# A change to a kernel

A Trainium2 kernel in raw Bass. Each change is traced through the code before it is run; then its result is given, and at the end why.

## The inputs

From the reference program:

~~~python
D_MODEL = 1024
BATCH = 1
SEQ = 1024
DEPTH = 2
HEAD_DIM = 64
N_HEADS_A = 8
N_HEADS_B = 8
W_A = N_HEADS_A * HEAD_DIM
W_B = N_HEADS_B * HEAD_DIM
DILATED_PAIRS = ((128, 1), (512, 4), (2048, 16))
DSW_BLOCK = 64
GRID_W = 64
NA_ROWS = 8
NA_COLS = 16
NA_COL_BLOCK = 16
NA_COL_REGION = NA_COL_BLOCK + NA_COLS
N_HEADS_C = D_MODEL // (2 * HEAD_DIM)
DIFF_BLOCK = 128
D_FF = -(-8 * D_MODEL // (3 * 256)) * 256
RMS_EPS = 1e-6
SUBLN_EPS = 1e-5
kernel_name = "hybrid_dilated_natten_diffattn_encoder"
_drawn_inputs = setup_inputs
def setup_inputs(seed: int = 0) -> dict:
    key = jax.random.key(seed)
    ks = jax.random.split(key, 24)
    f32 = jnp.float32
    def w(k, shape, fan_in):
        return jax.random.normal(k, shape, f32) * fan_in ** -0.5
    def gain(k, n):
        return 1.0 + 0.02 * jax.random.normal(k, (n,), f32)
    D = D_MODEL
    WC = N_HEADS_C * 2 * HEAD_DIM
    return {
        "x": jax.random.normal(ks[0], (BATCH, SEQ, D), f32),
        "a0_norm": gain(ks[1], D),
        "a0_w_in": w(ks[2], (D, 3 * W_A + 3 * W_B), D),
        "a0_w_out": w(ks[3], (W_A + W_B, D), W_A + W_B),
        "a0_rpb": 0.1 * jax.random.normal(ks[4], (N_HEADS_B, 2 * NA_ROWS - 1, 2 * NA_COLS - 1), f32),
        "f0_norm": gain(ks[5], D),
        "f0_w_gate": w(ks[6], (D, D_FF), D),
        "f0_w_up": w(ks[7], (D, D_FF), D),
        "f0_w_down": w(ks[8], (D_FF, D), D_FF),
        "a1_norm": gain(ks[9], D),
        "a1_w_qkv": w(ks[10], (D, 3 * WC), D),
        "a1_w_out": w(ks[11], (WC, D), WC),
        "a1_lam_q1": 0.1 * jax.random.normal(ks[12], (HEAD_DIM,), f32),
        "a1_lam_k1": 0.1 * jax.random.normal(ks[13], (HEAD_DIM,), f32),
        "a1_lam_q2": 0.1 * jax.random.normal(ks[14], (HEAD_DIM,), f32),
        "a1_lam_k2": 0.1 * jax.random.normal(ks[15], (HEAD_DIM,), f32),
        "a1_subln": gain(ks[16], 2 * HEAD_DIM),
        "f1_norm": gain(ks[17], D),
        "f1_w_gate": w(ks[18], (D, D_FF), D),
        "f1_w_up": w(ks[19], (D, D_FF), D),
        "f1_w_down": w(ks[20], (D_FF, D), D_FF),
        "final_norm": gain(ks[21], D),
    }
def setup_inputs(seed=0):
    import zlib
    import numpy as np
    out = dict(_drawn_inputs(seed))
    spreads = {}
    factors = {'a0_norm': 5.161,
     'a0_rpb': 4.173,
     'f0_norm': 2.894,
     'a1_norm': 3.099,
     'a1_lam_q2': 200.0,
     'a1_subln': 26.054,
     'f1_norm': 14.59,
     'final_norm': 20.719}
    for name, (base, spread) in spreads.items():
        noise = np.random.default_rng([zlib.crc32(name.encode()), seed]).standard_normal(out[name].shape)
        drawn = base * np.exp(spread * noise) if base else spread * noise
        out[name] = __import__('jax').numpy.asarray(drawn.astype(out[name].dtype))
    for name, factor in factors.items():
        out[name] = (out[name] * factor).astype(out[name].dtype)
    return out
~~~

## The kernel

This version passes the check below. Parts that the changes do not touch are left out, as marked.

~~~python
import math
import numpy as np
import concourse.bass as bass
from concourse import mybir
D = 1024
T = 1024
KC = D // 128
DH = 64
F = 2816
FT = F // 128
NP = 8
NQ = T // 128
# ... lines 13 to 15 left out
GRID, ROWS, COLS = 64, 8, 16
BIG = 1e30
BIAS_W = T + (NQ - 1) * 128
EDGE_ROWS, MID_ROWS = 14, 10
TAB_B = (EDGE_ROWS + MID_ROWS) * GRID
PROJ = 3 * NP
W_ATTN = [0, PROJ + KC + 2 * FT]
# ... lines 23 to 25 left out
def key_tiles(kind, n):
    if kind != "B":
        return 0, NQ
    lo = max(0, min(2 * n - ROWS // 2, 2 * NQ - ROWS))
    hi = max(0, min(2 * n + 1 - ROWS // 2, 2 * NQ - ROWS)) + ROWS
    return lo // 2, (hi + 1) // 2 - lo // 2
def bias_start(kind, n):
    if kind != "B":
        return 128 * (NQ - 1 - n)
    first = 2 * key_tiles("B", n)[0] - 2 * n
# ... lines 36 to 38 left out
def build(nc, x_in, wstrips, wdown, gains, subln, lams, ali_a, ali_c, tab_b, out):
# ... lines 40 to 42 left out
    def sb(name, shape, dt=f32):
        size = int(np.prod(shape[1:])) * 4
        t = nc.alloc_sbuf_tensor_at(name, shape, dt, offset=place[0])
        place[0] += -(-size // 32) * 32
        return t
    HH = sb("HH", [128, KC, T], f32r)
    HL = sb("HL", [128, KC, T], f32r)
    RSTD = sb("RSTD", [128, T])
    WS = sb("WS", [128, 2, 2, 1024], f32r)
    WR = sb("WR", [128, 2, 512])
    IDENT = sb("IDENT", [128, 128])
    ONES = sb("ONES", [128, 128])
    GAIN = sb("GAIN", [128, 5, KC])
# ... lines 56 to 61 stand in the diff
    KS = sb("KS", [128, 2, 2, T], f32r)
    QR = sb("QR", [128, 2, T])
    VS = sb("VS", [128, 2, NQ, 256], f32r)
    BIAS = sb("BIAS", [128, 2, 2, BIAS_W])
    AT = sb("AT", [128, 2, NQ, 2, 256], f32r)
    E0 = sb("E0", [128, T])
    E1 = sb("E1", [128, 2, T])
# ... lines 69 to 71 left out
    X = sb("X", [128, KC, T])
    SQ = sb("SQ", [128, 2, T])
    ACC = sb("ACC", [128, T])
# ... lines 75 to 78 left out
    YL = sb("YL", [128, 2, T])
# ... lines 80 to 89 left out
    AL = sb("AL", [128, T], f32r)
    y_dram = nc.dram_tensor("y_scratch", [KC, 128, T], f32, kind="Internal").ap()
    x_dram = nc.dram_tensor("x_scratch", [128, KC, T], f32, kind="Internal").ap()
    PS = nc.alloc_psum_tensor("PS", [128, 8, 512], f32)
    S_BANK, T_BANK, PV_BANK, FILL_BANK = (0, 2), 4, 6, 7
# ... lines 95 to 111 stand in the diff
    def unit(P, n, m, kind):
        return 8 * P + 2 * (n // 2) + m if kind != "C" else 64 + 4 * (P - 8) + n // 2
    def t_count(P, n, m, kind):
        return 16 * P + 2 * n + m + 1 if kind != "C" else 128 + 8 * (P - 8) + n + 1
    def iterations(eng, body, head, layer):
# ... lines 117 to 124 left out
        else:
            head(8, 0, "C")
            with eng.Fori(0, 3) as i:
                for par in range(2):
# ... lines 129 to 140 stand in the diff
        def raw(w):
            for x in range(2):
                if not (isinstance(w, int) and w == 0):
                    e.wait_ge(S["w_lo"], 2 * w + x - 1)
                e.dma_start(WR[:, x, :], wstrips[w, x]).then_inc(S[f"raw_full{x}"], 16)
        def load_x(src):
            for c in range(4):
                e.dma_start(X[:, 2 * c:2 * c + 2, :], src[:, 2 * c:2 * c + 2, :]).then_inc(S[f"x_full{c}"], 16)
        def bias(P, par, kind):
            e.wait_ge(S["ttr_done"], 1 + 16 * (P - 1) if not isinstance(P, int) or P else 1)
            if kind == "C":
                e.dma_start(BIAS[:, par, 0, :], ali_c[P - 8]).then_inc(S[f"bias_full{par}"], 16)
            else:
                src, w = (ali_a, BIAS_W) if kind == "A" else (tab_b, TAB_B)
                pair = P if kind == "A" else P - 4
                e.dma_start(BIAS[:, par, :, 0:w], src[pair]).then_inc(S[f"bias_full{par}"], 16)
        def attention(layer):
            P0 = 8 * layer
# ... lines 159 to 188 left out
        def out_projection(o):
            last = 8 * o + 7
# ... lines 191 to 216 left out
        e.dma_start(SUBG[:, 0:1], subln).then_inc(S["gains_full"], 16)
        for c in range(2):
            e.dma_start(X[:, 2 * c:2 * c + 2, :], x_in[:, 2 * c:2 * c + 2, :]).then_inc(S[f"x_full{c}"], 16)
        for x in range(2):
            e.dma_start(WR[:, x, :], wstrips[0, x]).then_inc(S[f"raw_full{x}"], 16)
        for c in range(2, 4):
            e.dma_start(X[:, 2 * c:2 * c + 2, :], x_in[:, 2 * c:2 * c + 2, :]).then_inc(S[f"x_full{c}"], 16)
        raw(1)
# ... lines 225 to 233 stand in the diff
        for k in range(KC):
            e.wait_ge(S["out_ready"], k + 1)
            e.dma_start(out[:, k, :], X[:, k, :]).then_inc(S["out_full"], 16)
        e.wait_ge(S["out_full"], 16 * KC)
    def pool_program(e):
        e.memset(ONES[:, :], 1.0).then_inc(S["ones_ready"], 1)
        e.memset(IDENT[:, :], 0.0).then_inc(S["ident_ready"], 1)
        e.memset(EPS[:, 0:1], RMS_EPS).then_inc(S["ones_ready"], 1)
        e.memset(EPS[:, 1:2], SUBLN_EPS).then_inc(S["ones_ready"], 1)
# ... lines 243 to 245 left out
        def norm1(P, n, kind):
            k0, nk = key_tiles(kind, n)
# ... lines 248 to 260 left out
    def act_program(e):
        def w_split(w, slot, used=None):
            if used:
                e.wait_ge(S[used[0]], used[1])
            for x in range(2):
                e.wait_ge(S[f"raw_full{x}"], 16 * w + 16)
                e.activation(WS[:, slot, 0, 512 * x:512 * x + 512], WR[:, x, :], ACT.Copy).then_inc(S["w_hi"], 1)
        def prep_chunk(N, j, b):
            if not (isinstance(j, int) and 8 * N + j < 1):
                e.wait_ge(S["sadd"], 8 * N + j - 1)
            e.activation(SQ[:, b, :], X[:, j, :], ACT.Square).then_inc(S["sq_done"], 1)
            if N < 4:
# ... lines 273 to 279 stand in the diff
            q = QR[:, par, 128 * n:128 * n + 128]
            e.activation(XY[0:64, 0, :], q[0:64], ACT.Copy).then_inc(S["xy_act"], 1)
            e.activation(XY[64:128, 1, :], q[64:128], ACT.Copy).then_inc(S["xy_act"], 1)
# ... lines 283 to 299 stand in the diff
                dst = VS[:, par, 4 * vv:4 * vv + 4, 0:128]
                src = PS[:, PV_BANK, :].rearrange("p (k d) -> p k d", k=4)
            else:
                dst = VS[:, par, 4 * vv:4 * vv + 4, :].rearrange("p k (m s d) -> p k m s d", m=2, s=2)[:, :, :, 0, :]
                src = PS[:, PV_BANK, :].rearrange("p (k m d) -> p k m d", k=4, m=2)
            e.activation(dst, src, ACT.Copy).then_inc(S["vhi_done"], 1)
        def hi(P, n, m, kind):
            k0, nk = key_tiles(kind, n)
            b = m if kind != "C" else (n // 2) % 2
            e.wait_ge(S["t_done"], t_count(P, n, m, kind))
            e.wait_ge(S["pv_done"], unit(P, n, m, kind) + 1)
            c = 128 * (n % 2)
            e.activation(AT[:, b, k0:k0 + nk, 0, c:c + 128],
                         banks(T_BANK, 2)[:, 0:128 * nk].rearrange("p (k q) -> p k q", k=nk),
                         ACT.Copy).then_inc(S["hi_done"], 1)
        def y_copy(P, n, m, kind):
# ... lines 316 to 318 left out
            e.activation(YS[0:64, m, :], PS[64:128, PV_BANK, 0:256], ACT.Copy).then_inc(S["y_copy"], 1)
# ... lines 320 to 325 left out
            else:
                e.dma_start(y_dram[P, 64 * m:64 * m + 64, c:c + 256], YS[0:64, m, :]).then_inc(S[f"y_out{m}"], 16)
        def attention(layer):
# ... lines 329 to 339 stand in the diff
                exp(P, 0, 0, kind)
                xy(P, par, 1)
                exp(P, 0, 1, kind)
                if kind == "C":
                    escale(P, 0)
# ... lines 345 to 374 stand in the diff
                            y_dma(P, n, 0, kind)
                        y_dma(P, n, 1 if kind != "C" else 0, kind)
            iterations(e, body, start, layer)
        def out_projection(o):
            for k in range(KC):
                b = k % 2
                e.wait_ge(S[f"yl_full{b}"], 16 * (4 * o + k // 2 + 1))
                if o == 0:
# ... lines 383 to 392 stand in the diff
            N = 2 * o + 1
            e.wait_ge(S["fill_done"], 48 * (o + 1))
            with e.Fori(0, KC // 2) as i:
                for b in range(2):
                    j = 2 * i + b
                    w_split(W_OUT[o] + j + 1, (b + 1) % 2, ("op_done", 1 + 16 * o + 2 * j))
# ... lines 399 to 401 left out
        def ffn(n):
            def body(t, first=False, last=False, final=False):
                TT = FT * n + t
                if not first:
                    e.wait_ge(S["d_full"], 16 * TT)
                    e.wait_ge(S["d_done"], 1 + 16 * (TT - 1))
                    e.activation(DS[:, 0, :], DR[:, :], ACT.Copy).then_inc(S["d_hi"], 1)
                    e.wait_ge(S["prod_done"], TT)
# ... lines 410 to 415 stand in the diff
                        w_split(W_FFN[n] + 2 * t + 2, 0, ("g_done", TT + 1))
            body(0, first=True)
            with e.Fori(1, FT - 1) as t:
                body(t)
            body(FT - 1, final=n == 1)
            body(FT, last=True)
            N = 2 * n + 2
            for j in range(KC):
                e.wait_ge(S["d_free"], 4 + 16 * (FT * (n + 1) - 1) + 2 * j + 2)
# ... lines 425 to 437 left out
        attention(0)
        out_projection(0)
        ffn(0)
# ... lines 441 to 446 stand in the diff
                e.wait_ge(S["w_hi"], 2 * w + x + 1)
                c = 512 * x
                e.tensor_tensor(WS[:, slot, 1, c:c + 512], WR[:, x, :], f(WS[:, slot, 0, c:c + 512]),
                                ALU.subtract).then_inc(S["w_lo"], 1)
        def zero_acc(N):
            if N:
                e.wait_ge(S["ssq_done"], N)
            e.memset(ACC[:, :], 0.0).then_inc(S["acc_zero"], 1)
        def prep_chunk(N, j, b):
            e.wait_ge(S["sq_done"], 8 * N + j + 1)
            e.wait_ge(S["acc_zero"], N + 1)
            if not (isinstance(j, int) and 8 * N + j == 0):
                e.wait_ge(S["sadd"], 8 * N + j)
            e.tensor_tensor(ACC[:, :], ACC[:, :], SQ[:, b, :], ALU.add).then_inc(S["sadd"], 1)
            if N < 4:
                e.wait_ge(S["xhi_done"], 8 * N + j + 1)
                e.scalar_tensor_tensor(out=HL[:, j, :], in0=X[:, j, :], scalar=GAIN[:, N, bass.ds(j, 1)],
# ... lines 464 to 476 stand in the diff
            elif k >= 4:
                e.wait_ge(S["tv_done"], 2 * P + 2)
                e.scalar_tensor_tensor(out=QR[:, par, c:c + 512], in0=ps, scalar=-DH ** -0.5, in1=r,
                                       op0=ALU.mult, op1=ALU.mult).then_inc(S["fill_evac"], 1)
            else:
                e.tensor_tensor(ps, ps, r, ALU.mult).then_inc(S["kmul_done"], 1)
                e.wait_ge(S["khi_done"], 4 * P + 2 * half + 2)
                e.tensor_tensor(KS[64:128, par, 0, c:c + 512], ps[0:64], f(KS[0:64, par, 0, c:c + 512]), ALU.subtract)
                e.tensor_tensor(KS[0:64, par, 1, c:c + 512], ps[64:128], f(KS[64:128, par, 1, c:c + 512]),
                                ALU.subtract).then_inc(S["fill_evac"], 1)
        def vlo(P, par, vv, kind):
            e.wait_ge(S["vhi_done"], 2 * P + vv + 1)
            if kind == "C":
                v = VS[:, par, 4 * vv:4 * vv + 4, :]
                dst, high = v[:, :, 128:256], v[:, :, 0:128]
                src = PS[:, PV_BANK, :].rearrange("p (k d) -> p k d", k=4)
            else:
                v = VS[:, par, 4 * vv:4 * vv + 4, :].rearrange("p k (m s d) -> p k m s d", m=2, s=2)
                dst, high = v[:, :, :, 1, :], v[:, :, :, 0, :]
                src = PS[:, PV_BANK, :].rearrange("p (k m d) -> p k m d", k=4, m=2)
            e.tensor_tensor(dst, src, f(high), ALU.subtract).then_inc(S["vlo_done"], 1)
        def xy(P, par, n):
            e.wait_ge(S["fill_evac"], 6 * P + (5 if n < 4 else 6))
# ... lines 500 to 505 left out
            e.tensor_tensor(XY[64:128, 3, :], q[64:128], f(XY[64:128, 1, :]), ALU.subtract).then_inc(S["xy_dve"], 1)
        def ttr(P, par, n, m, kind):
# ... lines 508 to 514 stand in the diff
                                   scale=1.0, scalar=3e38, op0=ALU.add, op1=ALU.min,
                                   accum_out=ST[:, n % 2, m:m + 1]).then_inc(S["ttr_done"], 1)
        def recip(P, n, m):
            e.wait_ge(S["exp_done"], 16 * P + 2 * n + m + 1)
            e.reciprocal(ST[:, n % 2, 4 + m:5 + m], ST[:, n % 2, 2 + m:3 + m]).then_inc(S["rec_done"], 1)
        def norm0(P, n, kind):
            k0, nk = key_tiles(kind, n)
            e.wait_ge(S["rec_done"], 16 * P + 2 * n + 1)
            e.tensor_scalar(E0[:, 0:128 * nk], E0[:, 0:128 * nk], ST[:, n % 2, 4:5], None,
                            ALU.mult).then_inc(S["p0_ready"], 1)
        def factors(P, n):
            e.wait_ge(S["exp_done"], 16 * P + 2 * n + 2)
            e.reciprocal(ST[:, n % 2, 4:6], ST[:, n % 2, 2:4]).then_inc(S["rec_done"], 1)
            e.wait_ge(S["rec_done"], 128 + 8 * P + n + 1 - 64)
# ... lines 529 to 535 stand in the diff
            b = m if kind != "C" else (n // 2) % 2
            e.wait_ge(S["hi_done"], t_count(P, n, m, kind))
            c = 128 * (n % 2)
            e.tensor_tensor(AT[:, b, k0:k0 + nk, 1, c:c + 128],
                            banks(T_BANK, 2)[:, 0:128 * nk].rearrange("p (k q) -> p k q", k=nk),
                            f(AT[:, b, k0:k0 + nk, 0, c:c + 128]), ALU.subtract).then_inc(S["lo_done"], 1)
        def y_add(P, n, m, kind):
            if kind == "C":
# ... lines 544 to 546 left out
                e.tensor_copy(YS[:, b, :], PS[:, PV_BANK, 0:256]).then_inc(S["y_done"], 1)
# ... lines 548 to 553 left out
        def negate(P, par):
            bias_ready(P, par, "B")
            for m in range(2):
                e.tensor_scalar(BIAS[:, par, m, 0:TAB_B], BIAS[:, par, m, 0:TAB_B], -1.0, None,
                                ALU.mult).then_inc(S["bneg_done"], 1)
        def attention(layer):
            P0, kind = 8 * layer, "AC"[layer]
# ... lines 561 to 589 stand in the diff
                    combine(P, 0)
                else:
                    recip(P, 0, 0)
                    norm0(P, 0, kind)
                    recip(P, 0, 1)
            def body(P, par, kind, nxt, looks):
                w = strip_of(P, layer)
# ... lines 597 to 611 stand in the diff
                        xy(P + 1, 1 - par, n - 6)
# ... lines 613 to 622 stand in the diff
                    if nxt and n in TV_AT:
                        vlo(P + 1, 1 - par, TV_AT[n], kind)
                    if kind == "C" and go:
                        combine(Pn, nn)
# ... lines 627 to 634 left out
                if nxt:
                    evac(P + 1, 1 - par, 5, layer)
            iterations(e, body, start, layer)
        def out_projection(o):
            for k in range(KC):
# ... lines 640 to 648 stand in the diff
            N = 2 * o + 1
            zero_acc(N)
# ... lines 651 to 662 left out
        def ffn(n):
            def body(t, first=False, last=False, final=False):
# ... lines 665 to 677 left out
                for ev in range(16):
                    if not first:
                        e.wait_ge(S["d_done"], 1 + 16 * (TT - 1) + ev + 1)
                        xs = X[:, ev // 2, 512 * (ev % 2):512 * (ev % 2) + 512]
# ... lines 682 to 687 stand in the diff
                        w_split(W_FFN[n] + 2 * t + 2, 0)
            body(0, first=True)
            with e.Fori(1, FT - 1) as t:
# ... lines 691 to 693 left out
            N = 2 * n + 2
# ... lines 695 to 713 left out
        e.sem_inc(S["d_free"], 4)
# ... lines 715 to 719 left out
        out_projection(0)
        ffn(0)
# ... lines 722 to 727 stand in the diff
    def pe_program(e):
        def three(ps, wh, wl, xh, xl, start, stop):
# ... lines 730 to 748 stand in the diff
                    e.wait_ge(S["w_lo"], 2 * w + 1 + g // 12)
                if prep is not None and part == 0:
                    e.wait_ge(S["xlo_done"], 8 * prep + c + 1)
                wt = WS[:, slot, 1 if part == 2 else 0, 128 * c:128 * c + 128]
                xt = (HL if part == 1 else HH)[:, c, 512 * h:512 * h + 512]
                last = e.matmul(ps, wt, xt, start=g == 0, stop=g == 23)
            if b == 24:
                last.then_inc(S["fill_done"], 1)
        fill_par = [0]
        def tv(P, par, vv, kind):
            e.wait_ge(S["fill_evac"], 6 * P + vv + 1)
            for k in range(4):
                c = 512 * vv + 128 * k
                last = e.transpose(PS[:, PV_BANK, 128 * k:128 * k + 128], QR[:, par, c:c + 128], IDENT[:, :])
            last.then_inc(S["tv_done"], 1)
        def qk(P, par, n, kind, fresh=False):
            k0, nk = key_tiles(kind, n)
            e.wait_ge(S["xy_dve"], 8 * P + n + 1)
            for m in range(2):
                e.wait_ge(S["ttr_done"], 1 + 16 * P + (0 if fresh else 2 * n + m - 1))
                for c in range(0, nk, 4):
                    wd = 128 * min(4, nk - c)
                    k = 128 * (k0 + c)
                    ps = PS[:, S_BANK[m] + c // 4, 0:wd]
                    e.matmul(ps, XY[:, m, :], KS[:, par, m, k:k + wd], start=True, stop=False)
                    last = e.matmul(ps, XY[:, 2 + m, :], KS[:, par, m, k:k + wd], start=False, stop=True)
                last.then_inc(S["qk_done"], 1)
        def turn(P, n, m, kind):
# ... lines 777 to 783 stand in the diff
            last.then_inc(S["t_done"], 1)
        def pv(P, par, n, m, kind):
            b = m if kind != "C" else (n // 2) % 2
            u = unit(P, n, m, kind)
            e.wait_ge(S["lo_done"], 1 + t_count(P, n, m, kind))
            e.wait_ge(S["y_done"], 1 + u)
            e.wait_ge(S["vlo_done"], 2 * P + 2)
            a0, na = key_tiles(kind, n - 1)
            b0, nb = key_tiles(kind, n)
            both = list(range(max(a0, b0), min(a0 + na, b0 + nb)))
            tiles = [(k, 0, 256) for k in both]
            tiles += [(k, 0, 128) for k in range(a0, a0 + na) if k not in both]
            tiles += [(k, 128, 256) for k in range(b0, b0 + nb) if k not in both]
            todo = []
            for k, lo_, hi_ in tiles:
                if kind == "C":
                    passes = [(0, 0), (0, 1), (128, 0)]
                    todo += [(VS[:, par, k, v:v + 128], AT[:, b, k, p, lo_:hi_], lo_, hi_) for v, p in passes]
                else:
                    v = VS[:, par, k, 128 * m:128 * m + 128]
                    todo += [(v, AT[:, b, k, p, lo_:hi_], lo_, hi_) for p in range(2)]
            for i, (v, p, lo_, hi_) in enumerate(todo):
                last = e.matmul(PS[:, PV_BANK, lo_:hi_], v, p, start=i == 0, stop=i == len(todo) - 1)
            last.then_inc(S["pv_done"], 1)
        def attention(layer):
            P0, kind, N = 8 * layer, "AC"[layer], 2 * layer
# ... lines 810 to 864 stand in the diff
                    w = W_OUT[o] + j
                    for h in range(2):
                        ps = PS[:, 2 * b + h, :]
                        e.wait_ge(S["op_free"], 16 * o + 2 * j + h + 1)
                        for k in range(KC):
                            if h == 0 and k % 4 == 0:
                                e.wait_ge(S["w_lo"], 2 * w + 1 + k // 4)
                            if h == 0 and b == 0:
                                e.wait_ge(S["ylo_done"], 8 * o + k + 1)
                            last = three(ps, WS[:, b, 0, 128 * k:128 * k + 128], WS[:, b, 1, 128 * k:128 * k + 128],
# ... lines 875 to 877 left out
        def ffn(n):
            N = 2 * n + 1
            def body(t, first=False, last=False):
# ... lines 881 to 885 left out
                for step in range(16):
                    if not last:
                        gate, h, c0 = step < 8, (step // 4) % 2, 2 * (step % 4)
                        slot = 0 if gate else 1
# ... lines 890 to 898 stand in the diff
                                e.wait_ge(S["w_lo"], 2 * (w + slot) + 1 + c // 4)
                            if first and step < 4:
                                e.wait_ge(S["xlo_done"], 8 * N + c + 1)
                            mm = three(ps, WS[:, slot, 0, 128 * c:128 * c + 128], WS[:, slot, 1, 128 * c:128 * c + 128],
# ... lines 903 to 931 left out
        ffn(0)
        attention(1)
# ... lines 934 to 939 stand in the diff
            sync_program(e)
        @block.gpsimd
# ... lines 942 to 962 left out
def table_b_index():
    par, col = np.divmod(np.arange(128), GRID)
    first = np.clip(col - COLS // 2, 0, GRID - COLS)
# ... lines 966 to 1021 left out
~~~

## The check

Each version is built for the chip and then run in the instruction-level simulator with its race detector on. The run must end, and the outputs must be finite and agree with the reference within bounds. A version can fail by a data race, a semaphore race, a deadlock, NaN or inf, wrong values, a read of memory that it has not written, or a refusal by the build. The simulator fills memory that was never written with NaN and refuses most reads of bytes that still belong to an earlier tile.

## Change 1, to the kernel above

~~~diff
--- before.py
+++ after.py
@@ -56,6 +56,7 @@
     SUBG = sb("SUBG", [128, 2])
     NEGLAM = sb("NEGLAM", [128, 4])
     EPS = sb("EPS", [128, 2])
+    RT = sb("RT", [128, 2, NQ])
     ST = sb("ST", [128, 2, 8])
     region = place[0]
     XY = sb("XY", [128, 4, 128], f32r)
@@ -95,17 +96,23 @@
     G_BANK, U_BANK, D_BANK, SSQ_BANK = 0, 2, 4, 4
     def banks(a, n, w=512):
         return PS[:, a:a + n, 0:w].rearrange("p a b -> p (a b)")
+    def e_tile(kind, n, m, w=T):
+        if m:
+            return E1[:, n % 2, 0:w]
+        if kind == "C" and n % 2:
+            return BIAS[:, 0, 1, 0:w]
+        return E0[:, 0:w]
     def f(ap):
         return ap.bitcast(f32)
     S = {}
     for name in ("ones_ready ident_ready gains_full consts_ready lam_ready acc_zero "
                  "raw_full0 raw_full1 w_hi w_lo "
                  "x_full0 x_full1 x_full2 x_full3 x_saved "
-                 "sq_done xhi_done xlo_done sadd ssq_done sqrt_done rstd_done "
+                 "sq_done xhi_done xlo_done sadd ssq_done sqrt_done rinv_done spread_done rstd_done "
                  "fill_done fill_evac kmul_done khi_done tv_done vhi_done vlo_done "
                  "xy_act xy_dve bias_full0 bias_full1 bneg_done qk_done ttr_done exp_done rec_done "
                  "p0_ready p1_ready c1_ready escaled t_done hi_done lo_done pv_done y_copy y_done "
-                 "y_out0 y_out1 yl_full0 yl_full1 yhi_done ylo_done ysq_done yssq_done ysqrt_done yrec_done ynorm_done "
+                 "y_out0 y_out1 yl_full0 yl_full1 yhi_done ylo_done ysq_done yssq_done ysqrt_done yrec_done yspread_done ynorm_done "
                  "dve_passed pool_passed op_done op_free g_done u_done gmul_done sil_done umul_done prod_done ahi_done alo_done "
                  "d_full d_hi d_lo d_done d_free xy_zero out_ready out_full").split():
         S[name] = nc.alloc_semaphore(name)
@@ -129,12 +136,17 @@
                     body(8 + 2 * i + par, par, "C", "C", True)
             body(14, 0, "C", "C", True)
             body(15, 1, "C", None, False)
-    FILLS = [(0, 0, 24), (1, 0, 24), (2, 0, 24), (3, 0, 12), (3, 12, 24), (4, 0, 24), (5, 0, 12), (5, 12, 24)]
-    EVAC_AT = {1: 0, 2: 1, 3: 2, 5: 3, 6: 4}
+    def thirds(k, a, b):
+        c = (b - a) // 3
+        return [(k, a, a + c), (k, a + c, a + 2 * c), (k, a + 2 * c, b)]
+    FILLS = [thirds(0, 0, 24), thirds(1, 0, 12), [(1, 12, 24), None, (2, 0, 12)], thirds(2, 12, 24),
+             thirds(3, 0, 24), thirds(4, 0, 12), [(4, 12, 24), None, (5, 0, 12)], thirds(5, 12, 24)]
+    EVAC_START = {1: 0, 4: 2, 5: 3}
+    EVAC_MID = {2: 1, 6: 4}
     TV_AT = {2: 0, 4: 1}
     SPLIT_AT = {0: 4, 3: 5, 6: 6}
-    def w_base(P):
-        return 3 * P if not isinstance(P, int) or P < 8 else W_ATTN[1] + 3 * (P - 8)
+    SPLIT_USED = {0: 6, 3: 8, 6: 10}
+    FIRST_BANKS = [7, 3, 2, 1, 0, 7]
     def strip_of(P, layer):
         return 3 * P if layer == 0 else 3 * P + (W_ATTN[1] - 24)
     def sync_program(e):
@@ -225,9 +237,10 @@
         attention(0)
         out_projection(0)
         ffn(0)
-        e.wait_ge(S["d_free"], 4 + 16 * FT)
-        e.dma_start(x_dram, X[:, :, :]).then_inc(S["x_saved"], 16)
-        e.wait_ge(S["x_saved"], 16)
+        for j in range(KC):
+            e.wait_ge(S["d_free"], 4 + 16 * (FT - 1) + 2 * j + 2)
+            e.dma_start(x_dram[:, j, :], X[:, j, :]).then_inc(S["x_saved"], 16)
+        e.wait_ge(S["x_saved"], 16 * KC)
         attention(1)
         out_projection(1)
         ffn(1)
@@ -273,7 +286,11 @@
                 e.activation(HH[:, j, :], X[:, j, :], ACT.Copy, scale=GAIN[:, N, bass.ds(j, 1)]).then_inc(S["xhi_done"], 1)
         def root(N):
             e.wait_ge(S["ssq_done"], N + 1)
-            e.activation(RSTD[:, :], banks(SSQ_BANK, 2), ACT.Sqrt, scale=1.0 / D, bias=EPS[:, 0:1]).then_inc(S["sqrt_done"], 1)
+            e.activation(RT[:, 0, :], PS[:, SSQ_BANK, 0:NQ], ACT.Sqrt, scale=1.0 / D,
+                         bias=EPS[:, 0:1]).then_inc(S["sqrt_done"], 1)
+        def rstd(N):
+            e.wait_ge(S["spread_done"], N + 1)
+            e.activation(RSTD[:, :], banks(SSQ_BANK, 2), ACT.Copy).then_inc(S["rstd_done"], 1)
         def xy(P, par, n):
             e.wait_ge(S["fill_evac"], 6 * P + (5 if n < 4 else 6))
             e.wait_ge(S["qk_done"], 1 + 16 * P + 2 * n)
@@ -283,17 +300,17 @@
         def exp(P, n, m, kind):
             k0, nk = key_tiles(kind, n)
             e.wait_ge(S["ttr_done"], 1 + 16 * P + 2 * n + m + 1)
-            t = (E0[:, 0:128 * nk] if m == 0 else E1[:, n % 2, 0:128 * nk])
+            t = e_tile(kind, n, m, 128 * nk)
             e.activation(t, t, ACT.Exp, scale=-1.0, bias=ST[:, n % 2, m:m + 1],
                          accum_out=ST[:, n % 2, 2 + m:3 + m]).then_inc(S["exp_done"], 1)
         def escale(P, n):
             e.wait_ge(S["c1_ready"], 8 * P + n + 1 - 64)
             e.activation(E1[:, n % 2, :], E1[:, n % 2, :], ACT.Copy, scale=ST[:, n % 2, 6:7]).then_inc(S["escaled"], 1)
-        def khi(P, par, kk):
+        def khi(P, par, kk, bank=FILL_BANK):
             e.wait_ge(S["kmul_done"], 2 * P + kk + 1)
             c = 512 * kk
-            e.activation(KS[0:64, par, 0, c:c + 512], PS[0:64, FILL_BANK, :], ACT.Copy).then_inc(S["khi_done"], 1)
-            e.activation(KS[64:128, par, 1, c:c + 512], PS[64:128, FILL_BANK, :], ACT.Copy).then_inc(S["khi_done"], 1)
+            e.activation(KS[0:64, par, 0, c:c + 512], PS[0:64, bank, :], ACT.Copy).then_inc(S["khi_done"], 1)
+            e.activation(KS[64:128, par, 1, c:c + 512], PS[64:128, bank, :], ACT.Copy).then_inc(S["khi_done"], 1)
         def vhi(P, par, vv, kind):
             e.wait_ge(S["tv_done"], 2 * P + vv + 1)
             if kind == "C":
@@ -329,11 +346,12 @@
             P0, kind = 8 * layer, "AC"[layer]
             w0 = strip_of(P0, layer)
             w_split(w0 + 1, 1, ("u_done", FT * layer) if layer else None)
+            rstd(2 * layer)
             w_split(w0 + 2, 0, ("fill_done", 6 * P0 + 2))
             vhi(P0, 0, 0, kind)
-            khi(P0, 0, 0)
+            khi(P0, 0, 0, FIRST_BANKS[2])
             vhi(P0, 0, 1, kind)
-            khi(P0, 0, 1)
+            khi(P0, 0, 1, FIRST_BANKS[3])
             w_split(w0 + 3, 1, ("fill_done", 6 * P0 + 4))
             def start(P, par, kind):
                 xy(P, par, 0)
@@ -345,30 +363,34 @@
             def body(P, par, kind, nxt, looks):
                 w = strip_of(P, layer)
                 for n in range(NQ):
-                    after = n + 1 if n < NQ - 1 else 8
                     go = n < NQ - 1 or looks
-                    Pn, nn, parn = (P, n + 1, par) if n < NQ - 1 else (P + 1, 0, 1 - par)
-                    if nxt and EVAC_AT.get(n) in (2, 3):
-                        khi(P + 1, 1 - par, EVAC_AT[n] - 2)
-                    hi(P, n, 0, kind)
+                    Pn, nn = (P, n + 1) if n < NQ - 1 else (P + 1, 0)
+                    if nxt and EVAC_START.get(n) in (2, 3):
+                        khi(P + 1, 1 - par, EVAC_START[n] - 2)
+                    if kind != "C":
+                        hi(P, n, 0, kind)
                     if go:
                         exp(Pn, nn, 0, kind)
+                    if kind == "C" and go:
+                        exp(Pn, nn, 1, kind)
                     if n < NQ - 2:
                         xy(P, par, n + 2)
                     elif looks:
                         xy(P + 1, 1 - par, n - 6)
-                    if kind != "C":
+                    if kind == "C":
+                        if go:
+                            escale(Pn, nn)
+                        hi(P, n, 0, kind)
+                    else:
                         hi(P, n, 1, kind)
-                    if go:
-                        exp(Pn, nn, 1, kind)
-                        if kind == "C":
-                            escale(Pn, nn)
+                        if go:
+                            exp(Pn, nn, 1, kind)
                     if nxt and n in TV_AT:
                         vhi(P + 1, 1 - par, TV_AT[n], kind)
                     if n % 2 and kind != "C":
                         y_copy(P, n, 0, kind)
                     if nxt and n in SPLIT_AT:
-                        w_split(w + SPLIT_AT[n], (par + SPLIT_AT[n]) % 2, ("fill_done", 6 * P + {0: 6, 3: 8, 6: 10}[n]))
+                        w_split(w + SPLIT_AT[n], (par + SPLIT_AT[n]) % 2, ("fill_done", 6 * P + SPLIT_USED[n]))
                     if n % 2:
                         if kind != "C":
                             y_copy(P, n, 1, kind)
@@ -383,10 +405,12 @@
                     e.activation(YH[:, k, :], YL[:, b, :], ACT.Copy).then_inc(S["yhi_done"], 1)
                 else:
                     if k >= 2:
-                        e.wait_ge(S["ynorm_done"], k - 1)
+                        e.wait_ge(S["yssq_done"], k - 1)
                     e.activation(SQ[:, b, :], YL[:, b, :], ACT.Square).then_inc(S["ysq_done"], 1)
                     e.wait_ge(S["yssq_done"], k + 1)
-                    e.activation(SQ[:, b, :], banks(SSQ_BANK, 2), ACT.Sqrt, scale=1.0 / 128,
+                    if k >= 2:
+                        e.wait_ge(S["yspread_done"], k - 1)
+                    e.activation(RT[:, b, :], PS[:, SSQ_BANK + b, 0:NQ], ACT.Sqrt, scale=1.0 / 128,
                                  bias=EPS[:, 1:2]).then_inc(S["ysqrt_done"], 1)
                     e.wait_ge(S["ynorm_done"], k + 1)
                     e.activation(YH[:, k, :], YL[:, b, :], ACT.Copy).then_inc(S["yhi_done"], 1)
@@ -410,6 +434,8 @@
                     e.activation(AH[:, :], PROD[:, :], ACT.Copy).then_inc(S["ahi_done"], 1)
                 if not last:
                     w_split(W_FFN[n] + 2 * t + 1, 1, ("op_done", 1 + 16 * (n + 1)) if first else ("u_done", TT))
+                    if first:
+                        rstd(2 * n + 1)
                     e.wait_ge(S["gmul_done"], TT + 1)
                     e.activation(SIL[:, :], banks(G_BANK, 2), ACT.Silu).then_inc(S["sil_done"], 1)
                     if not final:
@@ -441,6 +467,7 @@
         attention(1)
         out_projection(1)
         ffn(1)
+        rstd(4)
     def dve_program(e):
         def w_split(w, slot):
             for x in range(2):
@@ -464,13 +491,12 @@
                                        in1=f(HH[:, j, :]), op0=ALU.mult, op1=ALU.subtract).then_inc(S["xlo_done"], 1)
         def root(N):
             e.wait_ge(S["sqrt_done"], N + 1)
-            e.reciprocal(RSTD[:, :], RSTD[:, :]).then_inc(S["rstd_done"], 1)
-            e.wait_ge(S["rstd_done"], N + 1)
-        def evac(P, par, k, layer):
+            e.reciprocal(RT[:, 0, :], RT[:, 0, :]).then_inc(S["rinv_done"], 1)
+        def evac(P, par, k, layer, bank=FILL_BANK):
             e.wait_ge(S["fill_done"], 6 * P + k + 1)
             half = k % 2
             c = 512 * half
-            ps = PS[:, FILL_BANK, :]
+            ps = PS[:, bank, :]
             r = RSTD[:, c:c + 512]
             if k < 2:
                 e.tensor_tensor(QR[:, par, c:c + 512], ps, r, ALU.mult).then_inc(S["fill_evac"], 1)
@@ -508,7 +534,7 @@
             k0, nk = key_tiles(kind, n)
             e.wait_ge(S["qk_done"], 1 + 16 * P + 2 * n + m + 1)
             c = bias_start(kind, n)
-            t = (E0[:, 0:128 * nk] if m == 0 else E1[:, n % 2, 0:128 * nk])
+            t = e_tile(kind, n, m, 128 * nk)
             e.sem_inc(S["dve_passed"], 1)
             e.tensor_tensor_reduce(out=t, in0=banks(S_BANK[m], 2)[:, 0:128 * nk],
                                    in1=BIAS[:, par, m if kind != "C" else 0, c:c + 128 * nk],
@@ -529,7 +555,7 @@
             e.tensor_tensor(ST[:, n % 2, 6:7], ST[:, n % 2, 5:6], NEGLAM[:, 2:3], ALU.mult).then_inc(S["c1_ready"], 1)
         def combine(P, n):
             e.wait_ge(S["escaled"], 8 * P + n + 1 - 64)
-            e.scalar_tensor_tensor(out=E0[:, :], in0=E0[:, :], scalar=ST[:, n % 2, 4:5], in1=E1[:, n % 2, :],
+            e.scalar_tensor_tensor(out=e_tile("C", n, 0), in0=e_tile("C", n, 0), scalar=ST[:, n % 2, 4:5], in1=E1[:, n % 2, :],
                                    op0=ALU.mult, op1=ALU.add).then_inc(S["p0_ready"], 1)
         def lo(P, n, m, kind):
             k0, nk = key_tiles(kind, n)
@@ -561,29 +587,28 @@
             w0 = strip_of(P0, layer)
             w_split(w0 + 1, 1)
             if layer:
-                e.wait_ge(S["x_saved"], 16)
+                e.wait_ge(S["x_saved"], 16 * KC)
             e.memset(f(XY[:, 2:4, :]), 0.0).then_inc(S["xy_zero"], 1)
             e.wait_ge(S["xy_zero"], layer + 1)
-            evac(P0, 0, 0, layer)
+            e.wait_ge(S["rstd_done"], 2 * layer + 1)
+            evac(P0, 0, 0, layer, FIRST_BANKS[0])
             w_split(w0 + 2, 0)
-            evac(P0, 0, 1, layer)
+            evac(P0, 0, 1, layer, FIRST_BANKS[1])
             vlo(P0, 0, 0, kind)
-            evac(P0, 0, 2, layer)
+            evac(P0, 0, 2, layer, FIRST_BANKS[2])
             vlo(P0, 0, 1, kind)
-            evac(P0, 0, 3, layer)
-            evac(P0, 0, 4, layer)
+            evac(P0, 0, 3, layer, FIRST_BANKS[3])
+            evac(P0, 0, 4, layer, FIRST_BANKS[4])
             w_split(w0 + 3, 1)
-            evac(P0, 0, 5, layer)
-            def softmax(P, par, n, kind):
-                ttr(P, par, n, 0, kind)
-                ttr(P, par, n, 1, kind)
+            evac(P0, 0, 5, layer, FIRST_BANKS[5])
             def start(P, par, kind):
                 bias_ready(P, par, kind)
                 if kind == "B":
                     negate(P, par)
                     e.wait_ge(S["bneg_done"], 2 * (P - 4) + 2)
                 xy(P, par, 0)
-                softmax(P, par, 0, kind)
+                ttr(P, par, 0, 0, kind)
+                ttr(P, par, 0, 1, kind)
                 xy(P, par, 1)
                 if kind == "C":
                     factors(P, 0)
@@ -597,15 +622,24 @@
                 for n in range(NQ):
                     go = n < NQ - 1 or looks
                     Pn, nn, parn = (P, n + 1, par) if n < NQ - 1 else (P + 1, 0, 1 - par)
-                    if n in EVAC_AT and nxt:
-                        evac(P + 1, 1 - par, EVAC_AT[n], layer)
-                    lo(P, n, 0, kind)
+                    if nxt and n in EVAC_START:
+                        evac(P + 1, 1 - par, EVAC_START[n], layer)
                     if go:
                         if n == NQ - 1:
                             bias_ready(P + 1, 1 - par, kind)
                             if kind == "B":
                                 e.wait_ge(S["bneg_done"], 2 * (P + 1 - 4) + 2)
-                        softmax(Pn, parn, nn, kind)
+                        ttr(Pn, parn, nn, 0, kind)
+                    if kind == "C" and go:
+                        ttr(Pn, parn, nn, 1, kind)
+                    if kind != "C":
+                        lo(P, n, 0, kind)
+                        if go:
+                            recip(Pn, nn, 0)
+                            norm0(Pn, nn, kind)
+                            ttr(Pn, parn, nn, 1, kind)
+                    if nxt and n in EVAC_MID:
+                        evac(P + 1, 1 - par, EVAC_MID[n], layer)
                     if n < NQ - 2:
                         xy(P, par, n + 2)
                     elif looks:
@@ -613,10 +647,8 @@
                     if kind == "C":
                         if go:
                             factors(Pn, nn)
+                        lo(P, n, 0, kind)
                     else:
-                        if go:
-                            recip(Pn, nn, 0)
-                            norm0(Pn, nn, kind)
                         lo(P, n, 1, kind)
                         if go:
                             recip(Pn, nn, 1)
@@ -640,9 +672,9 @@
                 b = k % 2
                 if o == 1:
                     e.wait_ge(S["ysqrt_done"], k + 1)
-                    e.reciprocal(SQ[:, b, :], SQ[:, b, :]).then_inc(S["yrec_done"], 1)
-                    e.wait_ge(S["yrec_done"], k + 1)
-                    e.scalar_tensor_tensor(out=YL[:, b, :], in0=YL[:, b, :], scalar=SUBG[:, 1:2], in1=SQ[:, b, :],
+                    e.reciprocal(RT[:, b, :], RT[:, b, :]).then_inc(S["yrec_done"], 1)
+                    e.wait_ge(S["yspread_done"], k + 1)
+                    e.scalar_tensor_tensor(out=YL[:, b, :], in0=YL[:, b, :], scalar=SUBG[:, 1:2], in1=banks(2 * b, 2),
                                            op0=ALU.mult, op1=ALU.mult).then_inc(S["ynorm_done"], 1)
                 e.wait_ge(S["yhi_done"], 8 * o + k + 1)
                 e.tensor_tensor(YO[:, k, :], YL[:, b, :], f(YH[:, k, :]), ALU.subtract).then_inc(S["ylo_done"], 1)
@@ -682,6 +714,8 @@
                         e.tensor_tensor(xs, PS[:, D_BANK + ev % 4, :], xs, ALU.add).then_inc(S["d_free"], 1)
                     if ev == 5 and not last:
                         e.wait_ge(S["g_done"], TT + 1)
+                        if first:
+                            e.wait_ge(S["rstd_done"], 2 * n + 2)
                         g = banks(G_BANK, 2)
                         e.tensor_tensor(g, g, RSTD[:, :], ALU.mult).then_inc(S["gmul_done"], 1)
                     if ev == 8 and not last and not final:
@@ -722,6 +756,7 @@
         attention(1)
         out_projection(1)
         ffn(1)
+        e.wait_ge(S["rstd_done"], 5)
         for k in range(KC):
             e.scalar_tensor_tensor(out=X[:, k, :], in0=X[:, k, :], scalar=GAIN[:, 4, k:k + 1], in1=RSTD[:, :],
                                    op0=ALU.mult, op1=ALU.mult).then_inc(S["out_ready"], 1)
@@ -730,19 +765,30 @@
             e.matmul(ps, wh, xh, start=start, stop=False)
             e.matmul(ps, wh, xl, start=False, stop=False)
             return e.matmul(ps, wl, xh, start=False, stop=stop)
+        def sums(src, bank, done):
+            for t in range(NQ):
+                last = e.matmul(PS[:, bank, t:t + 1], src[:, 128 * t:128 * t + 128], ONES[:, 0:1],
+                                start=True, stop=True)
+            last.then_inc(S[done], 1)
+        def spread(col, bank, done):
+            for t in range(NQ):
+                last = e.matmul(PS[:, bank + t // 4, 128 * (t % 4):128 * (t % 4) + 128],
+                                col[:, t:t + 1].to_broadcast([128, 128]), IDENT[:, :], start=True, stop=True)
+            last.then_inc(S[done], 1)
         def ssq(N):
             e.wait_ge(S["sadd"], 8 * N + 8)
             e.wait_ge(S["ones_ready"], 1)
-            for h in range(2):
-                last = e.matmul(PS[:, SSQ_BANK + h, :], ONES[:, :], ACC[:, 512 * h:512 * h + 512], start=True, stop=True)
-            last.then_inc(S["ssq_done"], 1)
-        def fill(P, k, a, b, layer, prep=None):
+            sums(ACC, SSQ_BANK, "ssq_done")
+        def spread_rstd(N):
+            e.wait_ge(S["rinv_done"], N + 1)
+            spread(RT[:, 0, :], SSQ_BANK, "spread_done")
+        def fill(P, k, a, b, layer, prep=None, bank=None):
             w = strip_of(P, layer) + k // 2
             h = k % 2
             slot = (fill_par[0] + k // 2) % 2
-            if a == 0:
+            if a == 0 and bank is None:
                 e.wait_ge(S["fill_evac"], 6 * P + k)
-            ps = PS[:, FILL_BANK, :]
+            ps = PS[:, FILL_BANK if bank is None else bank, :]
             for g in range(a, b):
                 c, part = g // 3, g % 3
                 if h == 0 and g in (0, 12):
@@ -777,7 +823,7 @@
             k0, nk = key_tiles(kind, n)
             e.wait_ge(S["p0_ready" if m == 0 else "p1_ready"], 8 * P + n + 1)
             e.wait_ge(S["lo_done"], 1 + t_count(P, n, m, kind) - 1)
-            src = E0 if m == 0 else E1[:, n % 2, :]
+            src = e_tile(kind, n, m)
             for k in range(nk):
                 last = e.transpose(PS[:, T_BANK + k // 4, 128 * (k % 4):128 * (k % 4) + 128],
                                    src[:, 128 * k:128 * k + 128], IDENT[:, :])
@@ -810,55 +856,65 @@
             fill_par[0] = 0
             if layer:
                 e.wait_ge(S["d_free"], 4 + 16 * FT)
-            fill(P0, 0, 0, 24, layer, prep=N)
+            def first(k, prep=None):
+                fill(P0, k, 0, 24, layer, prep=prep, bank=FIRST_BANKS[k])
+            first(0, prep=N)
             ssq(N)
-            fill(P0, 1, 0, 24, layer)
+            first(1)
+            spread_rstd(N)
+            first(2)
             tv(P0, 0, 0, kind)
-            fill(P0, 2, 0, 24, layer)
+            first(3)
             e.wait_ge(S["vlo_done"], 2 * P0 + 1)
             tv(P0, 0, 1, kind)
-            for k in (3, 4, 5):
-                fill(P0, k, 0, 24, layer)
+            first(4)
+            e.wait_ge(S["fill_evac"], 6 * P0 + 1)
+            first(5)
             def start(P, par, kind):
                 qk(P, par, 0, kind, fresh=True)
             def body(P, par, kind, nxt, looks):
                 fill_par[0] = 1 - par
                 for n in range(NQ):
-                    turn(P, n, 0, kind)
+                    part = FILLS[n] if nxt else [None] * 3
+                    if kind != "C":
+                        turn(P, n, 0, kind)
                     if n < NQ - 1:
                         qk(P, par, n + 1, kind)
                     elif looks:
                         qk(P + 1, 1 - par, 0, kind)
-                    k, a, b = FILLS[n]
-                    third = (b - a) // 3
-                    if nxt:
-                        fill(P + 1, k, a, a + third, layer)
-                    if kind != "C":
-                        turn(P, n, 1, kind)
-                    if nxt:
-                        fill(P + 1, k, a + third, a + 2 * third, layer)
+                    if part[0]:
+                        fill(P + 1, *part[0], layer)
+                    turn(P, n, 1 if kind != "C" else 0, kind)
+                    if part[1]:
+                        fill(P + 1, *part[1], layer)
                     if nxt and n in TV_AT:
                         e.wait_ge(S["y_done"], 1 + unit(P, n, 0, kind))
                         tv(P + 1, 1 - par, TV_AT[n], kind)
-                    if n % 2:
+                    if n % 2 and kind != "C":
                         if nxt and n - 1 in TV_AT:
                             e.wait_ge(S["vlo_done"], 2 * (P + 1) + TV_AT[n - 1] + 1)
                         pv(P, par, n, 0, kind)
-                    if nxt:
-                        fill(P + 1, k, a + 2 * third, b, layer)
-                    if n % 2 and kind != "C":
-                        pv(P, par, n, 1, kind)
+                    if part[2]:
+                        fill(P + 1, *part[2], layer)
+                    if n % 2:
+                        if kind == "C" and nxt and n - 1 in TV_AT:
+                            e.wait_ge(S["vlo_done"], 2 * (P + 1) + TV_AT[n - 1] + 1)
+                        pv(P, par, n, 1 if kind != "C" else 0, kind)
             iterations(e, body, start, layer)
         def out_projection(o):
             if o == 1:
-                for k in range(KC):
-                    e.wait_ge(S["ysq_done"], k + 1)
+                for k in range(KC + 1):
+                    if k < KC:
+                        e.wait_ge(S["ysq_done"], k + 1)
+                        if k >= 2:
+                            e.wait_ge(S["ysqrt_done"], k - 1)
+                        sums(SQ[:, k % 2, :], SSQ_BANK + k % 2, "yssq_done")
                     if k:
-                        e.wait_ge(S["ysqrt_done"], k)
-                    for h in range(2):
-                        last = e.matmul(PS[:, SSQ_BANK + h, :], ONES[:, :], SQ[:, k % 2, 512 * h:512 * h + 512],
-                                        start=True, stop=True)
-                    last.then_inc(S["yssq_done"], 1)
+                        e.wait_ge(S["yrec_done"], k)
+                        if k >= 3:
+                            e.wait_ge(S["ynorm_done"], k - 2)
+                        spread(RT[:, (k - 1) % 2, :], 2 * ((k - 1) % 2), "yspread_done")
+                e.wait_ge(S["ynorm_done"], KC)
             with e.Fori(0, KC // 2) as i:
                 for b in range(2):
                     j = 2 * i + b
@@ -890,9 +946,11 @@
                         ps = PS[:, (G_BANK if gate else U_BANK) + h, :]
                         if step == 0:
                             e.wait_ge(S["sil_done"], TT)
+                        if step == 4 and first:
+                            ssq(N)
                         if step == 8:
                             if first:
-                                ssq(N)
+                                spread_rstd(N)
                             e.wait_ge(S["umul_done"], TT)
                         for c in (c0, c0 + 1):
                             if h == 0 and c % 4 == 0:
@@ -934,6 +992,7 @@
         out_projection(1)
         ffn(1)
         ssq(4)
+        spread_rstd(4)
     with nc.Block() as block:
         @block.sync
         def _(e):
~~~

### Trace

1. The diff, hunk by hunk.
 - `RT` [128, 2, NQ] is added ahead of `region`.
 - `e_tile` puts the m = 0 tiles of kind C at odd n in `BIAS[:, 0, 1]`. Semaphores `rinv_done`, `spread_done` and `yspread_done` are new.
 - `FILLS`, `EVAC_START`, `EVAC_MID` and `FIRST_BANKS` retime the fills.
 - Sync saves X in 8 DMAs, so `x_saved` reaches 128.
 - ACT: `root` works on 8 columns of bank 4 into RT. `rstd` copies banks 4-5 to RSTD. `exp`, `khi` and the attention body are reordered. The o == 1 norm uses RT.
 - DVE: reciprocal on RT, `evac` with a bank, `ttr`/`lo` reordered, and the norm reads `banks(2 * b, 2)`.
 - PE: `sums`, `spread`, first fills in banks 7, 3, 2, 1, 0, 7, new body order, and a pipelined `out_projection(1)` loop over k = 0..8. `ssq` moves to step 4 of the FFN.

2. RT and the two new matmul forms. `sums` has lhsT `src[:, 128*t:...]` and rhs `ONES[:, 0:1]`, giving column t = sum over partitions for token 128t+m. Eight groups share bank 4, each one a single matmul with start=True. The Trainium skill ("PSUM") says start clears bits and not data, so finished columns keep their values. `spread` gives out[m, n] = sum_p col[p]·IDENT[p, n] = col[n], the broadcast RSTD needs. ACT writes RT, DVE inverts it after `sqrt_done`, and PE reads it after `rinv_done`. Is IDENT waited for before the first spread? `tv`, `turn`, `fill` and the attention prologue hold no such wait, so the passing code's wait would sit in the omitted main part before `attention(0)`; that line is left out.

3. Prologue, layer 0. PE: first(0) into bank 7, ssq into bank 4, first(1) into bank 3, wait `rinv_done` 1, spread into 4-5, first(2) into bank 2. ACT: `w_split(w0+1)`, then `rstd(0)` waits `spread_done` 1, which of the fills needs only 0 and 1, on strip w0. DVE waits `rstd_done` 1 before evac 0. No cycle appears. Fill 5 reuses bank 7 after `fill_evac` >= 1, which is evac 0. `qk` at banks 0-3 waits `xy_dve`, and DVE's xy waits `fill_evac` 5, so banks 3, 2, 1 and 0 have been read. Closed.

4. Kind A body. DVE issues ttr(n+1, 0), writing E0, ahead of lo(n, 0). Can PE still be reading E0 for turn(n, 0)? ttr waits `qk_done` 1+16P+2(n+1)+1, and PE issues `turn(P, n, 0)` before that qk. The Trainium skill ("TensorE") states that matmuls start and end in program order, so the transpose has finished. PE turn(n, 1) waits lo(n, 0), which waits hi(n, 0), which ACT issues before exp(n+1, 0). norm0(n+1) waits that exp's recip. No loop.

5. Fill timing, n = 1..6. Fill 1 begins at n=1 after evac 0 (START 1), and ends in part 0 of n=2. Fill 2 starts in part 2 of n=2 after evac 1 (MID 2); that evac needs only part 0 plus ttr(n+1, 1), whose qk is already issued. Fill 3 at n=4 waits evac 2 (START 4), whose khi ACT also places at the start of n=4. Fill 4 at n=5 waits evac 3 (START 5). Fill 5 in part 2 of n=6 waits evac 4 (MID 6). Strip splits wait for `fill_done` 6P+6, +8, +10, reached before n=0, at n=2 and at n=4. Closed.

6. Kind C. The m = 0 E tiles alternate E0 and `BIAS[:, 0, 1, 0:1024]`. The bias DMA for C fills only index 0 of the third dimension, and 1024 is below BIAS_W = 1920. ttr(n+2) reuses tile n only after qk(n+2), which follows turn(n). combine(n+1) waits `escaled`; ACT's escale waits `c1_ready`, issued by factors before lo(n). ACT's hi(n) waits turn(n), which waits p0_ready of n, set one iteration before. Closed.

7. FFN first body. ssq(1) at step 4 needs `sadd` 16, and steps 0-3 already required `xlo_done` 16. ACT root can then run, followed by the slot-1 split. PE at step 8 waits `rinv_done` and then the strip. gmul waits `rstd_done`. D matmuls in banks 4-5 come after products that depend on gmul, hence after ACT's read of banks 4-5. Closed as far as printed.

8. X save. The j wait is 4+16(FT-1)+2j+2, both halves of chunk j in the last trip. Eight DMAs add 16 each, and both waiters want 128, the full total. Closed.

9. `out_projection(1)` by hand, ACT side, contiguous in the diff for the o == 1 branch:
 - `Square` → `ysq_done`
 - wait `yssq_done` k+1
 - (k >= 2) wait `yspread_done` k-1
 - `Sqrt` → `ysqrt_done`
 - `e.wait_ge(S["ynorm_done"], k + 1)`
 - Copy to YH.
 Trip k=0: Square raises `ysq_done` to 1; after `yssq_done` 1, Sqrt raises `ysqrt_done` to 1; then ACT waits for `ynorm_done` >= 1. Square for k=1 comes after this wait.

10. DVE, k=0: wait `ysqrt_done` 1, reciprocal raises `yrec_done` to 1, then `e.wait_ge(S["yspread_done"], k + 1)` wants 1. Only afterwards does the scalar_tensor_tensor raise `ynorm_done`.

11. PE, k=0: wait `ysq_done` 1, sums into bank 4, `yssq_done` = 1. The `if k:` part is skipped, so no spread is issued. k=1: the first line is `e.wait_ge(S["ysq_done"], k + 1)`, wanting 2. The spread of index 0 stands below it in the same trip. Could `ysq_done` reach 2 some other way? Its only printed increment is ACT's Square, and Square for k=1 stands behind `ynorm_done` 1.

12. The cycle: PE waits `ysq_done` 2 ← ACT waits `ynorm_done` 1 ← DVE waits `yspread_done` 1 ← PE's spread, behind its own wait. All waits are in-order on their queues, and no timing avoids it. Before the change PE's sums alone fed ACT and DVE in each trip, so the same ACT wait was harmless; the loop now expects Square k+1 ahead of norm k.

13. The remaining accesses there: sums bank 4+k%2 waits `ysqrt_done` k-1 and spread reuse waits `ynorm_done` k-2, both correct distances. They are never reached past k=1.

14. Ranking: nothing found in layer 0, FFN 0 or layer 1 attention precedes it. The hang in `out_projection(1)` is certain on every schedule, with PE, ACT and DVE stopped at trip 1, 0 and 0. The forecast is a deadlock.

Verdict before the run: it deadlocks (chance of passing: 2 in 100).

### Result

The version deadlocked.

~~~text
DeadlockException: Deadlock detected!
simulate(): machine quiescent with 56 timeline(s) still parked — deadlock:
  core 0 I-13343: parked on SemWait { wait: SyncWait { sync_type: semaphore, id: 156, ant_name: Some("ysq_done"), wait_mode: sem_ge_imm, wait_value: Some(2), wait_reg: None }, receive_overhead_ns: 29 }
  core 0 I-14105: parked on SemWait { wait: SyncWait { sync_type: semaphore, id: 96, ant_name: Some("barrier_Pool_Activation_PE_DVE_SP_gather"), wait_mode: sem_ge_imm, wait_value: Some(4), wait_reg: None }, receive_overhead_ns: 8 }
  core 0 I-3434: parked on SemWait { wait: SyncWait { sync_type: semaphore, id: 161, ant_name: Some("ynorm_done"), wait_mode: sem_ge_imm, wait_value: Some(1), wait_reg: None }, receive_overhead_ns: 8 }
[cut]
~~~

## Trying a fix

Step 12 of the trace found this fault. The message parks one instruction on `ysq_done` at 2, PE's trip 1, and one on `ynorm_done` at 1, ACT's trip 0. A repair must let ACT issue Square k+1 before it waits for norm k; delaying only the copy keeps PE's pipelining.

~~~diff
--- before.py
+++ after.py
@@ -413,6 +413,7 @@
                     e.activation(RT[:, b, :], PS[:, SSQ_BANK + b, 0:NQ], ACT.Sqrt, scale=1.0 / 128,
                                  bias=EPS[:, 1:2]).then_inc(S["ysqrt_done"], 1)
-                    e.wait_ge(S["ynorm_done"], k + 1)
-                    e.activation(YH[:, k, :], YL[:, b, :], ACT.Copy).then_inc(S["yhi_done"], 1)
+                    for c in ([k - 1] if k else []) + ([k] if k == KC - 1 else []):
+                        e.wait_ge(S["ynorm_done"], c + 1)
+                        e.activation(YH[:, c, :], YL[:, c % 2, :], ACT.Copy).then_inc(S["yhi_done"], 1)
             N = 2 * o + 1
             e.wait_ge(S["fill_done"], 48 * (o + 1))
~~~

Square k+1 now precedes the wait for norm k, so PE can issue spread k. The copies still number eight, in order, and the last one needs only the spread of trip KC. Buffers `SQ` and `RT` keep their waits. The risk is the left-out `YL` load: it must need no more than `ylo_done` of two chunks back, which is likely with two buffers. A fault in later code that the hang hid is the other risk. Chance of passing: 80 in 100.

The patched version passed the check.

The run confirms that the delayed copy cures the hang; the patched version was not run on a chip. It keeps the pipelining, but the copy of chunk k-1 now also stands behind Square k and Sqrt k. The `YL` load was a guess at left-out lines. "needs only the spread of trip KC" is too narrow: norm 7 also stands behind `yhi_done` of chunk 6 on DVE, raised earlier by ACT. "A repair must let ACT issue Square k+1 before it waits for norm k" is too strong: PE could instead issue spread k ahead of its wait for `ysq_done` of chunk k+1, which breaks the cycle but gives up the pipelining.

## Why change 1 failed

The code decides this case: each engine runs its waits in program order, so a cycle of such waits hangs on every schedule. Before the change no result of trip k hung on the Square of trip k+1.

A chip (not run) would hang too. The debugging page of the Trainium skill names an unsatisfiable set of semaphore waits as a cause of hangs.

The trace in hindsight. The forecast was right. Steps 9 to 12 decided it.

Step 5 is false in "that evac needs only part 0 plus ttr(n+1, 1)". For kinds A and B, DVE also passes `lo(P, n, 0, kind)`, `recip(Pn, nn, 0)` and `norm0(Pn, nn, kind)` before the `EVAC_MID` evac. No cycle follows from it.

Step 2 rested on left-out lines for the IDENT wait, and step 7 partly so. The patched version keeps the fill schedule, `e_tile`, RT and the `x_saved` count, and its pass settles those doubts for this check.

To carry over. When a loop on one engine is software-pipelined so that result k is issued only after a wait for input k+1, check that the engine producing input k+1 does not first wait, in its own order, for something made from result k.
